# A change to a kernel

A Trainium2 kernel in raw Bass. Each change is traced through the code before it is run; then its result is given, and at the end why.

## The inputs

From the reference program:

~~~python
D_MODEL = 1024
BATCH = 1
SEQ = 1024
DEPTH = 1
DEC_BATCH = 8
DEC_SEQ = 4
PAST_LEN = 4096
PAGE_SIZE = 128
NSA_HEADS = 8
NSA_KV_HEADS = 2
NSA_GROUP = NSA_HEADS // NSA_KV_HEADS
HEAD_DIM = 64
CMP_BLOCK = 32
CMP_STRIDE = 16
CMP_HIDDEN = 2 * HEAD_DIM
SEL_BLOCK = 64
N_SEL = 16
WINDOW = 512
Q_BLOCK = 128
ROPE_THETA = 10000.0
HGRN_HEADS = 4
HGRN_DK = 128
HGRN_DV = 128
HGRN_CHUNK = 64
N_GROUPS = 4
EXPERTS_PER_GROUP = 8
N_EXPERTS = N_GROUPS * EXPERTS_PER_GROUP
TOP_K_EXPERTS = 2
D_EXPERT = 512
MOE_BLOCK = 128
NSA_WIDTH = NSA_HEADS * HEAD_DIM
KV_WIDTH = 2 * NSA_KV_HEADS * HEAD_DIM
HGRN_KW = HGRN_HEADS * HGRN_DK
HGRN_VW = HGRN_HEADS * HGRN_DV
IN_SPLITS = (NSA_WIDTH, KV_WIDTH, KV_WIDTH, KV_WIDTH, 3 * NSA_HEADS, HGRN_KW, HGRN_KW, HGRN_VW, HGRN_VW, D_MODEL, D_MODEL)
IN_WIDTH = sum(IN_SPLITS)
NORM_EPS = 1e-6
NEG = -1e9
BIG = 1e9
kernel_name = "nsa_hgrn2_hmoe_hybrid_step"
~~~

The reference program's inputs, by name, type and shape:

~~~text
x_prompt: float32 [1, 1024, 1024]
x_sample: float32 [8, 4, 1024]
cache_cmp_kv: float32 [1, 320, 128, 2, 2, 64]
cache_slc_kv: float32 [1, 320, 128, 2, 2, 64]
cache_win_kv: float32 [1, 8, 512, 2, 2, 64]
state_hgrn: float32 [1, 8, 4, 128, 128]
page_table: int32 [8, 32]
norm1: float32 [1, 1024]
w_in: float32 [1, 1024, 5400]
cmp_pe: float32 [1, 2, 32, 64]
cmp_w1: float32 [1, 2, 2048, 128]
cmp_b1: float32 [1, 2, 128]
cmp_w2: float32 [1, 2, 128, 64]
cmp_b2: float32 [1, 2, 64]
hgrn_lb_logits: float32 [2, 512]
hgrn_gnorm: float32 [1, 128]
w_proj_a: float32 [1, 512, 1024]
w_proj_b: float32 [1, 512, 1024]
w_out: float32 [1, 1024, 1024]
norm2: float32 [1, 1024]
w_router_group: float32 [1, 1024, 4]
b_router_group: float32 [1, 4]
w_router_expert: float32 [1, 4, 1024, 8]
b_router_expert: float32 [1, 4, 8]
w_exp_gate: float32 [1, 32, 1024, 512]
w_exp_up: float32 [1, 32, 1024, 512]
w_exp_down: float32 [1, 32, 512, 1024]
final_norm: float32 [1024]
~~~

## The kernel

This version passes the check below. Parts that the changes do not touch are left out, as marked.

~~~python
import math
from contextlib import ExitStack
import numpy as np
import concourse.bass as bass
from concourse import mybir
from concourse.alu_op_type import AluOpType as ALU
ACT = mybir.ActivationFunctionType
AX = mybir.AxisListType
F32 = mybir.dt.float32
I32 = mybir.dt.int32
U32 = mybir.dt.uint32
F32R = mybir.dt.float32r
# ... lines 13 to 16 left out
NSEQ, NNEW = 8, 4
NSMP = NSEQ * NNEW
QT = SEQ // P
NT = QT + 1
TPAD = NT * P
HD = 64
HEADS, KVH, GRP = 8, 2, 4
KVW = 2 * KVH * HD
# ... lines 25 to 27 left out
CBLK, CSTR = 32, 16
# ... lines 29 to 33 left out
SUB = 16
# ... lines 35 to 38 left out
NB = NE + NOVER
# ... lines 40 to 51 left out
class Kernel:
    def __init__(self, nc, ctx):
# ... lines 54 to 56 left out
        with ExitStack() as places:
            for name, words in (("ks", SEQ), ("kw", SEQ), ("qr", 2 * 4 * P)):
# ... lines 59 to 112 left out
    def sem(self, name):
        group = self.sems[self.stages % 2]
        if self.taken == len(group):
            group.append(self.ctx.enter_context(self.nc.semaphore(name)))
        self.taken += 1
        return group[self.taken - 1]
    def pin(self, eng):
        eng.sem_inc(self.pinned, 1)
# ... lines 121 to 164 left out
    def __init__(self, eng, sem, per=0, i=0):
        self.eng, self.sem, self.per, self.i, self.n = eng, sem, per, i, 0
# ... lines 167 to 174 left out
def bc(a, axis, n):
    u = a.unsqueeze(axis)
    shape = list(u.shape)
    shape[axis] = n
    return u.broadcast_to(shape)
# ... lines 180 to 242 left out
        step = Steps(dve, step_sem)
# ... lines 244 to 310 left out
def project(k, hT, w, out, wbuf, wsplit, z, before):
# ... lines 312 to 329 left out
    def vector(dve):
        dve.sem_inc(w_split, 2)
# ... lines 332 to 341 left out
    def tensor(pe):
        pe.sem_inc(multiplied, 2 * N)
# ... lines 344 to 355 left out
    def scalar(act):
        act.sem_inc(copied, BANKS)
        for u in range(2):
            act.sem_inc(stored[u], 16)
# ... lines 360 to 377 left out
def columns_rotary(k, d, res, hT, wbuf, wsplit, ident, rows_out, before):
# ... lines 379 to 399 left out
    def sync(sp):
# ... lines 401 to 416 left out
        for src, new_p, new_s in ((d["zn"][:, 512:512 + KVW], "cmp_p", "cmp_s"), (d["slc_rows"], "slc_p", "slc_s")):
            sp.dma_start(d[new_p], src[0:SEQ, :]).then_inc(rows_out, 16)
            sp.dma_start(d[new_s], src[SEQ:SEQ + NSMP, :]).then_inc(rows_out, 16)
# ... lines 420 to 422 left out
    def vector(dve):
        dve.sem_inc(w_split, 2)
        def split(i, u):
            n = 2 * i + u
            dve.wait_ge(w_loaded[u], 16 * i + 16)
            dve.wait_ge(multiplied, N * (n + 1))
            nc.vector.tensor_copy(high[:, u], wbuf[:, u]).then_inc(w_high, 1)
            dve.wait_ge(w_high, n + 1)
            nc.vector.tensor_tensor(low[:, u], wbuf[:, u], high[:, u].bitcast(F32), ALU.subtract).then_inc(w_split, 1)
        def rotary(t):
# ... lines 433 to 438 left out
            cos, sin = bc(tab[:, 0:H2], 1, NR), bc(tab[:, H2:HD], 1, NR)
# ... lines 440 to 454 left out
        with dve.Fori(0, NT) as i:
            split(i, 0)
            split(i, 1)
# ... lines 458 to 460 left out
        with dve.Fori(NT, rounds) as i:
            split(i, 0)
            split(i, 1)
    def tensor(pe):
        pe.sem_inc(multiplied, 2 * N)
# ... lines 466 to 502 left out
    def scalar(act):
        act.sem_inc(copied, BANKS)
        act.sem_inc(act_copied, 1)
        act.sem_inc(kv_stored, 32)
        for u in range(2):
            act.sem_inc(stored[u], 16)
# ... lines 509 to 520 left out
        def keep_queries(i):
            act.wait_ge(transposed, 2 * i + 1)
            nc.scalar.activation(res["qT"][:, :, tile(i)], ps[:, 6].rearrange("p (j n) -> p j n", j=4), ACT.Copy)
            nc.scalar.activation(res["qrT"][:, :, tile(i)], ps[:, 7].rearrange("p (j n) -> p j n", j=4), ACT.Copy
# ... lines 525 to 571 left out
class Compress:
    def __init__(self, k, d, name, halves, chunks, ident, ckT, cv, c0):
        self.k, self.d, self.ident, self.ckT, self.cv = k, d, ident, ckT, cv
# ... lines 575 to 584 left out
        self.kv_summed, self.ckv_ready, self.step = s("kv_summed"), s("ckv_ready"), s("c_step")
        self.c0_summed, self.c0_ready = s("c0_summed"), s("c0_ready")
    def sync_start(self, sp):
        d = self.d
        for to, src in ((self.w1, d["cmp_w1"].rearrange("p (c j n) -> p c j n", c=2, j=16)),
# ... lines 590 to 592 left out
            sp.dma_start(to, src).then_inc(self.params_loaded, 16)
    def pe_start(self, pe):
# ... lines 595 to 601 left out
        pe.sem_inc(self.hid_summed, 2)
        pe.sem_inc(self.kv_summed, 1)
    def dve_start(self, dve):
# ... lines 605 to 607 left out
        dve.sem_inc(self.dve_copied, 2)
        dve.sem_inc(self.hid_ready, 2)
        dve.sem_inc(self.ckv_ready, 1)
        self.k.nc.vector.memset(self.t, 0.0).then_inc(self.c0_ready, 1)
        dve.wait_ge(self.c0_ready, 2)
    def act_start(self, act):
        act.sem_inc(self.act_copied, 2)
    def turn(self, pe, it, c, source):
        nc, ps, n = self.k.nc, self.k.ps, self.n
        for s2 in range(8):
            m = c * 8 + s2
            pe.wait_ge(self.act_copied if m % 2 == 0 else self.dve_copied, it * 8 + m // 2 + 1)
            for h in range(KVH):
                for half in range(self.halves):
                    o = h * n + half * self.chunks
                    lo = ((c * KVH + h) * CSTR + 2 * s2) * HD
                    ins = nc.tensor.transpose(ps[:, s2 % 4, o:o + self.chunks], source(half)[:, lo:lo + P],
                                              self.ident[0:self.chunks, 0:self.chunks])
            ins.then_inc(self.chunks_transposed, 1)
    def hidden(self, pe, it, c, parts=(0, 1)):
# ... lines 628 to 633 left out
        for part in parts:
            for s2 in range(8):
                x = self.xT[:, c, s2].rearrange("p (h n) -> p h n", h=KVH)[:, :, part:part + n - 1]
                ins = nc.tensor.matmul(out, self.w1[:, c, part * 8 + s2], x,
                                       start=(part + s2 == 0), stop=(part + s2 == 8))
# ... lines 639 to 655 left out
    def copies(self, eng, it, c, pieces):
        nc, ps, w = self.k.nc, self.k.ps, KVH * self.n
        eng.wait_ge(self.hid_summed, it * 2 + c + 1)
        for s2 in pieces:
            eng.wait_ge(self.chunks_transposed, it * 16 + c * 8 + s2 + 1)
            if s2 % 2 == 0:
                nc.scalar.activation(self.xT[:, c, s2], ps[:, s2 % 4, 0:w], ACT.Copy).then_inc(self.act_copied, 1)
            else:
                nc.vector.tensor_copy(self.xT[:, c, s2], ps[:, s2 % 4, 0:w]).then_inc(self.dve_copied, 1)
# ... lines 665 to 672 left out
        step = Steps(dve, self.step, 6 + self.halves, it)
        step.n = 3 * c
# ... lines 675 to 687 left out
        step = Steps(dve, self.step, 6 + self.halves, it)
        step.n = 6
# ... lines 690 to 732 left out
class Ahead:
    def __init__(self, k, end):
        at = 28672
        self.kT = k.arena[:, at:at + KVH * 16 * P]
        at += KVH * 16 * P
        self.xc = shaped(k.arena[:, at:at + CHW], (2, CHW // 2))
        at += CHW
        self.pages, self.lane = k.arena[:, at:at + 2 * NSEQ], k.arena[:, at + 2 * NSEQ:at + 2 * NSEQ + 1]
        at += 2 * NSEQ + 1
        self.chunk_f, self.chunk = (shaped(k.arena[:, at + m * 6 * NSEQ:at + (m + 1) * 6 * NSEQ], (3, 2 * NSEQ)) for m in (0, 1))
        self.over = at + 12 * NSEQ
# ... lines 744 to 749 left out
    def rows(self, nc, d, to, b, c):
        for half in range(2):
            at = 2 * b + half
            nc.gpsimd.indirect_dma_start(
                to[:, half], None, d["cache_cmp"].rearrange("r (c n) -> (r c) n", c=2),
                bass.IndirectOffsetOnAxis(ap=self.chunk[:, c, at:at + 1].bitcast(I32), axis=0)).then_inc(self.xc_loaded[c], 16)
# ... lines 756 to 771 left out
def prompt_stage(k, d, res, stash, ident, ahead):
# ... lines 773 to 778 left out
    qr = [shaped(p, (2, 4, P)) for p in part("qr")]
# ... lines 780 to 789 left out
    sem = lambda what: k.sem(f"p_{what}")
# ... lines 791 to 859 left out
    def sync(sp):
# ... lines 861 to 870 left out
        for i in range(QT):
            sp.wait_ge(x_ready, i + 1)
            for kv in range(KVH):
                sp.dma_start(d["oaT"].rearrange("(a g n) t -> a n g t", a=KVH, g=GRP)[kv, :, :, i * P:(i + 1) * P],
                             x[kv * HD:(kv + 1) * HD, i % 2].rearrange("p (g n) -> p g n", g=GRP)
# ... lines 876 to 883 left out
        to = acc[:, i % 2, br]
# ... lines 885 to 895 left out
    def gpsimd(pool):
# ... lines 897 to 899 left out
        for name, first in (("qT", SEQ), ("qrT", SEQ), ("ksT", SEQ), ("kwT", SEQ + WINDOW)):
            nc.gpsimd.tensor_copy(stash[name], res[name][..., first:first + NSMP])
# ... lines 902 to 904 left out
    def tensor(pe):
# ... lines 906 to 919 left out
        def full(n, i, g, c):
            pe.wait_ge(q_high, i + 1)
            bank = bank_free(n)
            for br, b, count, col, _ in runs(i)[0][c]:
                for kv in range(KVH):
                    r = slice(kv * HD, (kv + 1) * HD)
                    key = (ks if br == SEL else kw)[0][r, b * P:(b + count) * P]
                    ins = nc.tensor.matmul(ps[:, bank + kv, col:col + count * P], qr[0][r, i % 2, g], key,
                                           start=True, stop=True)
            ins.then_inc(unit_ready, 1)
        def edge(n, i, br, b, place):
# ... lines 931 to 933 left out
            for g in range(4):
                for kv in range(KVH):
                    r = slice(kv * HD, (kv + 1) * HD)
                    out = ps[:, bank + kv, g * w:(g + 1) * w]
                    if br == CMP:
                        nc.tensor.matmul(out, res["qT"][r, g, i * P:(i + 1) * P], res["ckT"][r, 0:w],
                                         start=(g == 0), stop=False)
                    else:
                        nc.tensor.matmul(out, qr[0][r, i % 2, g], (ks if br == SEL else kw)[0][r, b * P:(b + 1) * P],
                                         start=(g == 0), stop=False)
            for kv in range(KVH):
                ins = nc.tensor.matmul(ps[:, bank + kv, 0:4 * w].rearrange("p (g n) -> p g n", g=4),
                                       masked(i, br, b), bc(identR[:, 0:w], 1, 4), start=False, stop=True)
# ... lines 947 to 951 left out
        def score(n, i, br, b):
# ... lines 953 to 959 left out
            rows = [slice(kv * HD, (kv + 1) * HD) for kv in range(KVH)]
            outs = [ps[:, bank + kv].rearrange("p (g n) -> p g n", g=4) for kv in range(KVH)]
            if br == CMP:
                for r, out in zip(rows, outs):
                    nc.tensor.matmul(out, res["ckT"][r, 0:P], res["qT"][r, :, i * P:(i + 1) * P],
                                     start=True, stop=False)
            else:
                for m, (a, q) in enumerate(((0, 0), (0, 1), (1, 0))):
                    for r, out in zip(rows, outs):
                        nc.tensor.matmul(out, key[a][r, b * P:(b + 1) * P], qr[q][r, i % 2],
# ... lines 970 to 972 left out
            if mask is not None:
                for out in outs:
                    ins = nc.tensor.matmul(out, identR, bc(mask, 1, 4), start=False, stop=True)
            ins.then_inc(unit_ready, 1)
        def values(s):
# ... lines 978 to 983 left out
            for kv in range(KVH):
                c = slice(kv * HD, (kv + 1) * HD)
# ... lines 986 to 1019 left out
    def scalar(act):
        nc.scalar.activation(ks[0], res["ksT"][:, 0:SEQ], ACT.Copy).then_inc(keys_high, 1)
        nc.scalar.activation(kw[0], res["kwT"][:, WINDOW:WINDOW + SEQ], ACT.Copy).then_inc(keys_high, 1)
        def stage(i):
            if i >= 2:
                act.wait_ge(unit_ready, number[scores[tile_end[i - 2]]] + 1)
            nc.scalar.activation(qr[0][:, i % 2], res["qrT"][:, :, i * P:(i + 1) * P], ACT.Copy).then_inc(q_high, 1)
# ... lines 1027 to 1052 left out
    def vector(dve):
        step = Steps(dve, step_sem)
# ... lines 1055 to 1062 left out
        for b in range(3):
            nc.vector.tensor_reduce(rows_of[:, 2, b:b + 1], row[:, :, b * GRP:(b + 1) * GRP], AX.XY, ALU.add)
            for kv in range(KVH):
                at = kv * HD + b * GRP
                nc.vector.tensor_reduce(rows_of[:, kv, b:b + 1], ident[:, at:at + GRP], AX.X, ALU.add)
        step(nc.vector.tensor_reduce(signs, row[:, :, 0:3 * GRP].rearrange("p a (b g) -> p g a b", g=GRP), AX.XY,
# ... lines 1069 to 1080 left out
        def stage(i):
            dve.wait_ge(q_high, i + 1)
            nc.vector.tensor_tensor(qr[1][:, i % 2], res["qrT"][:, :, i * P:(i + 1) * P], qr[0][:, i % 2].bitcast(F32),
# ... lines 1084 to 1086 left out
        def full(n, i, g, c):
            dve.wait_ge(unit_ready, n + 1)
            bank = 2 * (n % PAIRS)
            for br, b, count, col, place in runs(i)[0][c]:
                ins = nc.vector.tensor_reduce(parts[:, br - 1, place, :, g], ps[:, bank:bank + 2, col:col + count * P],
                                              AX.X, ALU.max)
            ins.then_inc(units_read, 1)
        def edge(n, i, br, b, place):
# ... lines 1095 to 1097 left out
            to = by_head(nm[:, i % 2])[:, :, 0:GRP] if br == CMP else parts[:, br - 1, place]
            nc.vector.tensor_reduce(to, banks, AX.X, ALU.max).then_inc(units_read, 1)
            if ("edge", i, br, b, place) == maxima_units(i)[0][-1]:
                dve.wait_ge(units_read, other_number[units[n]] + 1)
                for branch in (SEL, WIN):
                    own = parts[:, branch - 1, 0:maxima_units(i)[1][branch]].rearrange("p s a g -> p a g s")
                    ins = nc.vector.tensor_reduce(by_head(nm[:, i % 2])[:, :, branch * GRP:(branch + 1) * GRP], own,
                                                  AX.X, ALU.max)
                ins.then_inc(maxima_ready, 1)
        def diagonal(to, bank, sign):
            rows = bc(ps[:, bank, 0:P], 1, 4)
# ... lines 1109 to 1114 left out
        def finish(n, i, part):
# ... lines 1116 to 1119 left out
            elif part == 1:
                for kv in range(KVH):
                    to = scale[:, kv * HD:kv * HD + 3 * GRP].rearrange("p (b g) -> p b g", b=3)
# ... lines 1123 to 1126 left out
                for kv in range(KVH):
                    to = scale[:, kv * HD:kv * HD + 3 * GRP].rearrange("p (b g) -> p b g", b=3)
# ... lines 1129 to 1134 left out
            else:
# ... lines 1136 to 1142 left out
                dve.sem_inc(units_read, 1)
# ... lines 1144 to 1170 left out
def sample_stage(k, d, stash, ident, c0, ahead):
    nc, ps = k.nc, k.ps
    R, CN, J = KVH * GRP * NNEW, 2 * P, 4
# ... lines 1174 to 1188 left out
    q, qr = k.buf(NSEQ, R), k.buf(NSEQ, R)
    vnew, wnew = k.buf(P)[0:NNEW], k.buf(P)[0:NNEW]
    chunk = ahead.chunk
    p, pcT = k.buf(CN)[0:R], k.buf(2, R)
    cover, same, forced = k.buf(2, NBLK), k.buf(R)[0:R], k.buf(2, NBLK)[0:R]
    imp, score, top = k.buf(NBLK)[0:R], k.buf(3, NBLK)[0:R], k.buf(2, 8)[0:R]
    fold, spread = k.buf(R), k.buf(P)[0:R]
    mx, mask, pm, row, nb = k.buf(NBLK), k.buf(NBLK - 1), k.buf(2), k.buf(P)[0:2], k.buf(2)
    rowmax, out, st = k.buf(R)[0:2], k.buf(2 * P + 3), k.buf(8)[0:R]
    o = k.buf(2, 3, P)[0:R]
    sem = lambda what: k.sem(f"s_{what}")
    params_loaded, consts_loaded, masks_reset = sem("params_loaded"), sem("consts_loaded"), sem("masks_reset")
    w1_loaded, w1_high, w1_split = ahead.w1_loaded, sem("w1_high"), sem("w1_split")
# ... lines 1202 to 1207 left out
    kv_summed, ckT_ready, cv_ready, q_ready = sem("kv_summed"), sem("ckT_ready"), sem("cv_ready"), sem("q_ready")
    keys_turned, keys_copied = sem("keys_turned"), sem("keys_copied")
    scores_ready, scores_copied, win_read = sem("scores_ready"), sem("scores_copied"), sem("win_read")
    cmp_scores, cmp_max, cmp_exp, cmp_probs = sem("cmp_scores"), sem("cmp_max"), sem("cmp_exp"), sem("cmp_probs")
    cmp_turned, pcT_ready, imp_summed = sem("cmp_turned"), sem("pcT_ready"), sem("imp_summed")
    cmp_out_summed, cmp_out_read = sem("cmp_out_summed"), sem("cmp_out_read")
    imp_ready, same_summed = sem("imp_ready"), sem("same_summed")
    mask_ready, mask_spread, pm_ready, pm_turned = sem("mask_ready"), sem("mask_spread"), sem("pm_ready"), sem("pm_turned")
# ... lines 1216 to 1222 stand in the diff
    HID, SCORE, VALUE, SMALL = 4, 6, ps[:, 7, 0:256], ps[:, 7, 256:512]
    turns = [("x", j) for j in range(LEAD)]
    for b in range(NSEQ + 1):
        for n in range(PIECES):
            if b * PIECES + n + LEAD < NSEQ * PIECES and b < NSEQ:
                turns.append(("x", b * PIECES + n + LEAD))
# ... lines 1229 to 1234 left out
    def sync(sp):
        for to, src in ((w2, d["cmp_w2"].rearrange("p (c n) -> p c n", c=2)), (b2k, d["cmp_b2k"]),
                        (b2v, d["cmp_b2v"].partition_broadcast(P).rearrange("p o n -> p (o n)"))):
            sp.dma_start(to, src).then_inc(params_loaded, 16)
        sp.wait_ge(masks_reset, 1)
        for j in range(J):
            sp.dma_start(wmask[j * R:(j + 1) * R, NNEW:NNEW + P], d["smask"][:, j * P:(j + 1) * P]).then_inc(consts_loaded, 16)
        for at in (0, NNEW + P):
            sp.dma_start(wmask[0:R, at:at + NNEW], d["smask"][:, WINDOW:]).then_inc(consts_loaded, 16)
        for to, src in ((cover, d["cover"].rearrange("p (b n) -> p b n", b=2)), (same, d["same"]),
                        (forced, d["forced"].rearrange("p (b n) -> p b n", b=2))):
            sp.dma_start(to, src).then_inc(consts_loaded, 16)
# ... lines 1247 to 1251 left out
        for b in range(NSEQ):
# ... lines 1253 to 1256 left out
            for br in range(3):
                for h in range(KVH):
                    sp.dma_start(d["branches"][br, new(b), h * 256:(h + 1) * 256].rearrange("t (g n) -> g t n", g=GRP),
# ... lines 1260 to 1262 left out
    def gpsimd(pool):
        def cmp_rows(b, c):
            ahead.rows(nc, d, xc[c], b, c)
        def slc_rows(b):
            for half in range(2):
                at = 2 * b + half
                nc.gpsimd.indirect_dma_start(
                    xs_pair[b % 2][:, half], None, d["cache_slc"],
                    bass.IndirectOffsetOnAxis(ap=chunk[:, 2, at:at + 1].bitcast(I32), axis=0)
                ).then_inc(xs_loaded[b % 2], 16)
        def add_mask(b):
            pool.wait_ge(pm_ready, b + 1)
            for half in range(2):
                a = s[:, half * 512:(half + 1) * 512].rearrange("p (m a c) -> p m a c", m=4, c=4)
                block = bc(bc(mask[:, half * 32:(half + 1) * 32], 2, 4), 1, 4)
                nc.gpsimd.tensor_tensor(a, a, block, ALU.add).then_inc(masked, 1)
# ... lines 1279 to 1284 stand in the diff
            if b >= 2:
                pool.wait_ge(pv_summed, b - 1)
            slc_rows(b)
            pool.wait_ge(x_turned, PIECES * b)
            cmp_rows(b, 1)
            add_mask(b - 1)
        add_mask(NSEQ - 1)
    def tensor(pe):
# ... lines 1293 to 1304 left out
        def turn(j):
            b, c, s2 = of(j)
            if s2 == 0:
                pe.wait_ge(xc_loaded[c], 32 * b + 32)
            to = ps[:, bank_free("x", j)].rearrange("p (n h) -> p h n", h=KVH)
            for h in range(KVH):
                for half in range(2):
                    at = (h * CSTR + 2 * s2) * HD
                    ins = nc.tensor.transpose(to[:, h, half * P:(half + 1) * P], xc[c][:, half, at:at + P], ident)
# ... lines 1314 to 1321 stand in the diff
            for part in range(2):
                n = KVH * (CN - part)
                ins = split_matmul(nc, ps[:, HID + c, 0:n], [a[c][:, part * UNIT + s2] for a in w1],
                                   [a[:, j % NX, KVH * part:KVH * part + n] for a in (xh, xl)],
                                   start=(s2 + part == 0), stop=(s2 + part == UNIT))
            ins.then_inc(x_used, 1)
            if s2 == UNIT - 1:
                pe.wait_ge(x_used, j + 1)
                pe.sem_inc(hid_summed, 1)
        def keys_values(b, c):
# ... lines 1332 to 1334 left out
            if c == 1:
                pe.wait_ge(out_copied, b)
                pe.wait_ge(mask_read, b + 1)
# ... lines 1338 to 1347 left out
        def quarters(b, lo, keys):
            for j in range(J):
                ins = nc.tensor.matmul(ps[j * R:(j + 1) * R, SCORE, lo:lo + keys(j).shape[1]], qr[:, b], keys(j),
# ... lines 1351 to 1370 left out
        def window_scores(b):
            pe.wait_ge(keys_copied, 9 * b + 9)
            pe.wait_ge(scores_copied, 2 * b + 2)
            mine = slice(b * NNEW, (b + 1) * NNEW)
            quarters(b, NNEW, lambda j: wT[:, j * P:(j + 1) * P])
            quarters(b, 0, lambda j: stash["ksT"][:, mine])
            quarters(b, NNEW + P, lambda j: stash["kwT"][:, mine]).then_inc(scores_ready, 1)
        def scores_of_blocks(b):
            pe.wait_ge(ckT_ready, b + 1)
            if b == 0:
                pe.wait_ge(q_ready, 1)
            nc.tensor.matmul(SMALL[0:R, 0:SCMP], q[:, b], ckT[:, 0:SCMP], start=True, stop=True).then_inc(cmp_scores, 1)
        def turn_cmp_probs(b):
            pe.wait_ge(cmp_probs, b + 1)
            nc.tensor.transpose(SMALL[:, 0:R], p[:, 0:P], ident[0:R, 0:R])
            nc.tensor.transpose(SMALL[0:SCMP - P, R:2 * R], p[:, P:SCMP], ident[0:R, 0:R]).then_inc(cmp_turned, 1)
        def importance(b):
# ... lines 1388 to 1390 left out
            for n, rows in enumerate((P, SCMP - P)):
                ins = nc.tensor.matmul(SMALL[0:R, 0:NBLK], pcT[0:rows, n], cover[0:rows, n], start=(n == 0), stop=(n == 1))
            ins.then_inc(imp_summed, 1)
        def same_heads(b):
            pe.wait_ge(imp_ready, b + 1)
            nc.tensor.matmul(SMALL[0:R, 0:NBLK], same, imp, start=True, stop=True).then_inc(same_summed, 1)
        def spread_mask(b):
            if b == 0:
                pe.wait_ge(folds_ready, 1)
            pe.wait_ge(mask_ready, b + 1)
            nc.tensor.matmul(SMALL[:, 0:NBLK - 1], spread, score[:, 0, 0:NBLK - 1], start=True, stop=True
# ... lines 1402 to 1409 left out
        def cmp_out(b):
            pe.wait_ge(cv_ready, b + 1)
            pe.wait_ge(win_read, b + 1)
            for n, rows in enumerate((P, SCMP - P)):
                ins = nc.tensor.matmul(ps[0:R, SCORE, 0:P], pcT[0:rows, n], cv[0:rows, n * P:(n + 1) * P],
# ... lines 1415 to 1428 left out
        def values(b):
# ... lines 1430 to 1432 left out
            for n in range(8):
                for j in range(J):
                    at = (4 * j + n % 4) * KVW + P
                    nc.tensor.matmul(VALUE[j * R:(j + 1) * R, 0:P], pT[:, n, j * R:(j + 1) * R], xs[:, n // 4, at:at + P],
                                     start=(n == 0), stop=(n == 7 and j > 0))
            nc.tensor.matmul(VALUE[0:R, 0:P], pnT[:, 0, 0:R], vnew, start=False, stop=True)
            for j in range(J):
                nc.tensor.matmul(VALUE[j * R:(j + 1) * R, P:2 * P], pwT[:, j * R:(j + 1) * R], xw[:, j, P:KVW],
                                 start=True, stop=(j > 0))
            nc.tensor.matmul(VALUE[0:R, P:2 * P], pnT[:, 1, 0:R], wnew, start=False, stop=True).then_inc(pv_summed, 1)
        def fold_out(b):
            pe.wait_ge(out_copied, b + 1)
            pe.wait_ge(cmp_out_read, b + 1)
            nc.tensor.matmul(ps[0:R, SCORE, 0:2 * P + 3], fold, out, start=True, stop=True).then_inc(folded, 1)
        for j in range(LEAD):
            turn(j)
        for b in range(NSEQ + 1):
            for n in range(PIECES):
# ... lines 1451 to 1481 left out
                        turn_cmp_probs(b)
                    if n == 14:
                        importance(b)
                    if n == 15:
                        same_heads(b)
                        key_scores(b, 1)
# ... lines 1488 to 1494 stand in the diff
            act.wait_ge(x_turned, j + 1)
            if j >= NX:
                act.wait_ge(x_used, j - NX + 1)
            nc.scalar.activation(xh[:, j % NX], ps[:, bank("x", j)], ACT.Copy).then_inc(x_high, 1)
        def tanh(b, c):
            act.wait_ge(cubed, 2 * b + c + 1)
            nc.scalar.activation(t, t, ACT.Tanh, scale=math.sqrt(2.0 / math.pi) * 0.044715).then_inc(tanh_ready, 1)
        def copy_keys(b, g):
            if g == 0:
                act.wait_ge(scores_ready, 3 * b)
                act.wait_ge(w1_split, 2)
# ... lines 1506 to 1512 left out
        def exp_of_blocks(b):
            act.wait_ge(cmp_max, b + 1)
            nc.scalar.activation(p[:, 0:SCMP], SMALL[0:R, 0:SCMP], ACT.Exp, scale=ATT_SCALE, bias=st[:, 1:2],
# ... lines 1516 to 1525 left out
            for half in range(2):
                act.wait_ge(probs_turned, 3 * b + half + 1)
                nc.scalar.activation(flat(pT[:, 4 * half:4 * half + 4]), ps[:, bank("probs", b, half)], ACT.Copy
                                     ).then_inc(act_pT, 1)
        def copy_out(b):
# ... lines 1531 to 1538 stand in the diff
                if b < NSEQ and j + LEAD < NSEQ * PIECES:
                    copy_high(j + LEAD)
                if b:
                    if n == 1:
                        tanh(b - 1, 1)
                    if n == 5:
# ... lines 1545 to 1552 left out
                    if n == 12:
                        exp_of_blocks(b)
                        copy_scores(b, 0)
                    if n == 15:
                        copy_scores(b, 1)
                if b and n == 9:
# ... lines 1559 to 1581 stand in the diff
                dve.wait_ge(x_used, j - NX + 1)
            nc.vector.tensor_tensor(xl[:, j % NX], ps[:, bank("x", j)], xh[:, j % NX].bitcast(F32), ALU.subtract
                                    ).then_inc(x_low, 1)
        def cube(b, c):
            dve.wait_ge(hid_summed, 2 * b + c + 1)
            if 2 * b + c:
# ... lines 1588 to 1602 left out
        def values_of_blocks(b):
            dve.wait_ge(kv_summed, 2 * b + 2)
            dve.wait_ge(cmp_out_summed, b)
            for half in range(2):
                rows = min(P, SCMP - half * P)
                c = slice(half * P, (half + 1) * P)
# ... lines 1609 to 1611 left out
        def window(b):
# ... lines 1613 to 1618 left out
            nc.vector.tensor_reduce(mx[:, NBLK - 1:NBLK], s[:, 2 * 512:SELW], AX.X, ALU.max)
            nc.vector.tensor_reduce(pm[:, 1:2], s[:, SELW:ALLW], AX.X, ALU.max)
        def block_maxima(b, half):
            dve.wait_ge(scores_copied, 2 * b + half + 1)
            a = s[:, half * 512:(half + 1) * 512].rearrange("p (m a c) -> p a m c", m=4, c=4)
            step(nc.vector.tensor_reduce(mx[:, half * 32:(half + 1) * 32], a, AX.XY, ALU.max))
        def max_of_blocks(b):
            dve.wait_ge(cmp_scores, b + 1)
            step(nc.vector.tensor_reduce(st[:, 0:1], SMALL[0:R, 0:SCMP], AX.X, ALU.max))
# ... lines 1628 to 1633 left out
        def copy_cmp_probs(b):
            dve.wait_ge(cmp_turned, b + 1)
            nc.vector.tensor_copy(pcT[:, 0], SMALL[:, 0:R])
            nc.vector.tensor_copy(pcT[0:SCMP - P, 1], SMALL[0:SCMP - P, R:2 * R]).then_inc(pcT_ready, 1)
        def copy_importance(b):
            dve.wait_ge(imp_summed, b + 1)
            nc.vector.tensor_copy(imp, SMALL[0:R, 0:NBLK]).then_inc(imp_ready, 1)
        def choose(b):
# ... lines 1642 to 1644 left out
            step(nc.vector.tensor_tensor(score[:, 0], SMALL[0:R, 0:NBLK], forced[:, 0], ALU.mult))
# ... lines 1646 to 1651 left out
        def maxima(b):
            dve.wait_ge(mask_spread, b + 1)
            nc.vector.tensor_copy(mask, SMALL[:, 0:NBLK - 1]).then_inc(mask_read, 1)
            dve.wait_ge(mask_read, b + 1)
            step(nc.vector.tensor_tensor(mx[:, 0:NBLK - 1], mx[:, 0:NBLK - 1], mask, ALU.add))
            nc.vector.tensor_reduce(pm[:, 0:1], mx, AX.X, ALU.max).then_inc(pm_ready, 1)
        def rows_max(b):
            dve.wait_ge(pm_turned, b + 1)
            step(nc.vector.tensor_reduce(rowmax, SMALL[0:2, 0:P].rearrange("p (j r) -> p r j", j=J), AX.X, ALU.max))
            nc.vector.tensor_scalar(row.rearrange("p (j r) -> p j r", j=J), bc(rowmax, 1, J), -ATT_SCALE, None,
# ... lines 1662 to 1665 left out
        def copy_cmp_out(b):
# ... lines 1667 to 1669 left out
            nc.vector.tensor_copy(o[:, b % 2, 0], ps[0:R, SCORE, 0:P]).then_inc(cmp_out_read, 1)
# ... lines 1671 to 1674 left out
        def final(b):
            dve.wait_ge(folded, b + 1)
            step(nc.vector.tensor_copy(st[:, 3:6], ps[0:R, SCORE, 2 * P:2 * P + 3]))
            step(nc.vector.tensor_tensor(st[:, 4:5], st[:, 3:4], st[:, 4:5], ALU.add))
            step(nc.vector.tensor_scalar(st[:, 4:6], st[:, 4:6], 1e-30, None, ALU.max))
            step(nc.vector.reciprocal(st[:, 6:8], st[:, 4:6]))
            for br in (1, 2):
# ... lines 1682 to 1687 stand in the diff
            for n in range(PIECES):
# ... lines 1689 to 1694 stand in the diff
                        window(b - 1)
                        block_maxima(b - 1, 1)
                    if n == 1:
                        gelu(b - 1, 1)
                        maxima(b - 1)
                    if n == 2:
# ... lines 1701 to 1747 left out
def hgrn_prompt_stage(k, d, ident):
    nc, ps = k.nc, k.ps
    NS = P // SUB
    W = HH * P
    lower = Lower(k, d, "hp")
    G, GS = 4, 2 * SUB
# ... lines 1754 to 1760 left out
    S, osq, nlbc = k.buf(HH, P), k.buf(HH, P), k.buf(HH)
    R, Rl = k.buf(HH, QT, (G - 1) * NS), k.buf(HH, QT, G)
    reset, tri = k.buf(W), k.buf(P)
    ss, last = k.buf(2, 3, HH), k.buf(2, HH)
    sem = lambda what: k.sem(f"hp_{what}")
# ... lines 1766 to 1784 left out
    def sync(sp):
# ... lines 1786 to 1788 left out
        for to, src in ((reset, d["reset"]), (tri, d["tri"])):
            sp.dma_start(to, src).then_inc(consts, 16)
# ... lines 1791 to 1795 left out
        for u in range(2):
            sp.sem_inc(stored[u], 16)
# ... lines 1798 to 1803 left out
    def scalar(act):
# ... lines 1805 to 1816 left out
        for h in range(HH):
# ... lines 1818 to 1826 left out
            for part in (R, Rl):
# ... lines 1828 to 1847 left out
    def tensor(pe):
        pe.wait_ge(v_loaded, 16)
        def inside(i, u):
            for h in range(HH):
# ... lines 1852 to 1856 left out
                for a in range(2):
                    for g in range(G):
                        at = g * GS + a * SUB
                        ins = nc.tensor.matmul(ps[g * GS:(g + 1) * GS, u, h * P + at:h * P + at + SUB],
                                               near[:, h, bass.ds((i * G + g) * 3 * SUB + a * SUB, GS)],
                                               qh[:, h, bass.ds(i * P + at, SUB)], start=True, stop=True)
# ... lines 1863 to 1867 left out
        def outputs(eng, i, u, r, more):
# ... lines 1869 to 1872 left out
            for h in range(HH):
                c = slice(h * P, (h + 1) * P)
# ... lines 1875 to 1878 left out
            for h in range(HH):
                c = slice(h * P, (h + 1) * P)
# ... lines 1881 to 1887 left out
    def vector(dve):
        lower.vector(dve)
        step = Steps(dve, step_sem)
        step(nc.vector.tensor_scalar(nlbc, lower.lbc, -1.0, None, ALU.mult))
        nc.vector.memset(flat(S), 0.0).then_inc(S_ready, 1)
        dve.sem_inc(o_ready, 2)
# ... lines 1894 to 1899 left out
        for h in range(HH):
# ... lines 1901 to 1918 left out
            step(nc.vector.tensor_tensor(R[:, h].rearrange("p t (g n) -> p t g n", g=G - 1), bc(middles, 2, G - 1),
# ... lines 1920 to 1922 left out
            r = R[:, h].rearrange("p t a -> p (t a)")
            nc.vector.tensor_scalar(r, r, 0.0, None, ALU.min).then_inc(diffs_ready, 1)
        dve.wait_ge(q_sigmoid, 1)
        step(nc.vector.scalar_tensor_tensor(out=flat(q), in0=flat(sg_q), scalar=DK ** -0.5, in1=flat(q),
                                            op0=ALU.mult, op1=ALU.mult))
# ... lines 1928 to 1936 left out
        def factors(i, u):
            for h in range(HH):
                t = qh[:, h, tile(i)].rearrange("p (n s) -> p n s", s=SUB)
                r = R[:, h, bass.ds(i, 1)].rearrange("p o (g n) -> p (o g) n", g=G - 1)
                nc.vector.tensor_tensor(qR[:, u, h].rearrange("p (g n s) -> p g n s", g=G - 1, s=SUB), bc(t, 1, G - 1),
# ... lines 1942 to 1951 left out
        def one_tile(eng, i, u, r, more):
            dve.wait_ge(att_ready, i + 1)
            nc.vector.tensor_tensor(att[:, u], ps[:, u].rearrange("p (h n) -> p h n", h=HH), bc(tri, 1, HH), ALU.mult
# ... lines 1955 to 1970 left out
            for h in range(HH):
                c = slice(h * P, (h + 1) * P)
# ... lines 1973 to 1980 left out
def merge_stage(k, d, ident, route):
# ... lines 1982 to 2007 left out
    S = k.buf(HH, NSEQ, DK)
# ... lines 2009 to 2011 left out
    rows = slice(SEQ, SEQ + N)
    sem = lambda what: k.sem(f"m_{what}")
# ... lines 2014 to 2026 left out
    sem = lambda what: k.sem(f"hs_{what}")
# ... lines 2028 to 2039 left out
    gates_of = lambda j: (j % KD, slice(0, 2 * W3) if j < KD else slice(2 * W3, NTOK))
    width = lambda j: 2 * W3 if j < KD else W3
    def sync(sp):
# ... lines 2043 to 2077 left out
        sp.sem_inc(x2_stored, 16)
        sp.sem_inc(h2_stored, 16)
# ... lines 2080 to 2088 left out
    def gpsimd(pool):
        pool.wait_ge(v_loaded, 32)
        pool.wait_ge(consts, 48)
        for h in range(HH):
            ins = nc.gpsimd.tensor_tensor(vm[:, h], bc(v[:, h], 1, NSEQ),
# ... lines 2094 to 2103 left out
    def scalar(act):
# ... lines 2105 to 2108 left out
        for to, src in ((flat(v), d["zh"][rows, 0:512]), (flat(hg), d["zh"][rows, 512:1024])):
            act.dma_start(to, src).then_inc(v_loaded, 16)
        for to, src in ((reset, d["reset4"]), (tri, d["blocktri"]), (seqmask, d["seqmask"])):
            act.dma_start(to, src).then_inc(consts, 16)
# ... lines 2113 to 2148 left out
        for to, src in ((wr, d["w_router"].rearrange("p (c n) -> p c n", c=KD)),
# ... lines 2150 to 2152 left out
            act.dma_start(to, src).then_inc(weights, 16)
# ... lines 2154 to 2160 left out
        act.sem_inc(h2T_ready, 1)
# ... lines 2162 to 2181 left out
    def tensor(pe):
# ... lines 2183 to 2262 left out
        pe.sem_inc(projected, 4)
        pe.sem_inc(h2_turned, 1)
# ... lines 2265 to 2295 left out
    def vector(dve):
# ... lines 2297 to 2300 left out
        step = Steps(dve, step_sem)
# ... lines 2302 to 2338 left out
        def masked():
            dve.wait_ge(kl_turned, 1)
            step(nc.vector.tensor_copy(flat(klT), ps[0:N, 5]))
            nc.vector.tensor_tensor(att, ps[0:N, 4, 0:HH * N].rearrange("p (h n) -> p h n", h=HH), bc(tri, 1, HH),
# ... lines 2343 to 2346 left out
        def squares():
# ... lines 2348 to 2350 left out
            nc.vector.tensor_reduce(ss[:, 0], osq, AX.X, ALU.add).then_inc(o_summed, 1)
# ... lines 2352 to 2366 left out
        def merge(n):
# ... lines 2368 to 2370 left out
            for s in range(2):
                at = g * W3 if g < 2 else 0
                ins = nc.vector.tensor_tensor(tmp[:, n % 2, s], ps[:, 2 * (n % 2) + s, 0:W3],
                                              m[:, part(n) % 2, s, at:at + W3], ALU.mult)
# ... lines 2375 to 2399 left out
        dve.sem_inc(x2_ready, 2)
        dve.sem_inc(logits_read, 1)
        def norm(t, u):
# ... lines 2403 to 2405 left out
            for half in range(2):
                c = slice(512 * half, 512 * half + 512)
# ... lines 2408 to 2416 left out
        def router(t):
# ... lines 2418 to 2433 left out
            step(nc.vector.tensor_reduce(e8, sel.rearrange("p g e -> p e g"), AX.X, ALU.add))
# ... lines 2435 to 2456 left out
def dispatch_stage(k, d, route, gather, blocks):
    nc, ps = k.nc, k.ps
    iota, valid, before, ones = k.buf(NE), k.buf(NT), k.buf(P), k.buf(P)
    hot, a, rank = k.buf(2, NT, NE), k.buf(NT, NE), k.buf(NT, NE)
    tmp, r, lim = k.buf(2, NT, NE), k.buf(2, NT), k.buf(EPG)
    more, upto, start, one = k.buf(NE), k.buf(NE), k.buf(NE), k.buf(NE)
# ... lines 2463 to 2470 left out
    def sync(sp):
        for to, src in ((iota, d["iota"][:, 0:NE]), (valid, d["valid"]), (before, d["before"]), (lim, d["limits"]),
                        (tbl, d["block_ids"]), (token, d["token_ids"])):
            sp.dma_start(to if to is not token else to.bitcast(I32), src).then_inc(consts, 16)
# ... lines 2475 to 2491 left out
    def vector(dve):
        step = Steps(dve, step_sem)
# ... lines 2494 to 2500 left out
        for n in range(2):
            ins = nc.vector.tensor_tensor(hot[:, n], bc(iota, 1, NT), route[:, :, n:n + 1].broadcast_to(shape),
# ... lines 2503 to 2518 left out
        step(nc.vector.tensor_reduce(r, tmp, AX.X, ALU.add))
        step(nc.vector.tensor_tensor(cmp_e, count.unsqueeze(2).broadcast_to([P, NE, 8]), bc(lim, 1, NE), ALU.is_gt))
        step(nc.vector.tensor_reduce(more, cmp_e, AX.X, ALU.add))
        step(nc.vector.tensor_tensor_scan(upto, one, more, 0.0, ALU.mult, ALU.add))
        step(nc.vector.tensor_tensor(start, upto, more, ALU.subtract))
        step(nc.vector.tensor_tensor(cmp_b, bc(upto, 1, NOVER), iota[:, 0:NOVER].unsqueeze(2)
                                     .broadcast_to([P, NOVER, NE]), ALU.is_le))
        step(nc.vector.tensor_reduce(tbl[:, NE:NB], cmp_b, AX.X, ALU.add))
# ... lines 2527 to 2530 left out
        for n in range(2):
            ins = nc.vector.tensor_tensor(cmp_r[:, n], r[:, n].unsqueeze(2).broadcast_to([P, NT, 8]), bc(lim, 1, NT),
                                          ALU.is_ge)
        step(ins)
        step(nc.vector.tensor_reduce(rb, cmp_r, AX.X, ALU.add))
        for n in range(2):
            ins = nc.vector.tensor_tensor(tmp[:, n], hot[:, n], bc(start, 1, NT), ALU.mult)
        step(ins)
        step(nc.vector.tensor_reduce(alt, tmp, AX.X, ALU.add))
# ... lines 2540 to 2551 left out
        step(nc.vector.scalar_tensor_tensor(out=r, in0=rb, scalar=-float(P), in1=r, op0=ALU.mult, op1=ALU.add))
        step(nc.vector.scalar_tensor_tensor(out=alt, in0=blk, scalar=float(P), in1=r, op0=ALU.mult, op1=ALU.add))
        step(nc.vector.scalar_tensor_tensor(out=scat, in0=r, scalar=float(NB + 1), in1=blk, op0=ALU.mult,
                                            op1=ALU.add))
# ... lines 2556 to 2561 left out
def experts_stage(k, d, ident, blocks):
# ... lines 2563 to 2571 left out
    src, index = k.buf(NB + 1), k.buf(2)
# ... lines 2573 to 2595 left out
    def sync(sp):
        sp.dma_start(src.bitcast(I32), d["source"].rearrange("(p n) o -> p (n o)", p=P)).then_inc(src_loaded, 16)
# ... lines 2598 to 2608 left out
        def step(eng, before, block, after):
            if after:
                load(GATE, *after)
                load(UP, *after)
            load(DOWN, *block)
        each_block(sp, first, step, lambda eng, block: None)
    def gpsimd(pool):
        pool.wait_ge(src_loaded, 16)
        with pool.Fori(0, rounds(pool)) as i:
            for u in range(2):
                n = 2 * i + u
                pool.wait_ge(x_turned, n + 1)
                nc.gpsimd.tensor_copy(index[:, u:u + 1].bitcast(I32), src[:, bass.ds(n, 1)].bitcast(I32)
# ... lines 2622 to 2627 left out
    def tensor(pe):
        for m in range(3):
            pe.sem_inc(summed[m], 2)
        pe.sem_inc(x_turned, 2)
# ... lines 2632 to 2674 left out
        def step(eng, before, block, after):
            gate(*block)
            turn_hid(*before)
            up(*block)
            if after:
                turn(*after)
            down(*before)
# ... lines 2682 to 2685 left out
    def scalar(act):
        act.sem_inc(y_read, 1)
        for u in range(2):
            act.sem_inc(stored[u], 16)
        def weight_high(m, n, u, r):
            act.wait_ge(loaded[m][u], 16 * r + 16)
            act.wait_ge(summed[m], n + 2)
            for half in range(2):
                c = slice(half * HALF, (half + 1) * HALF)
# ... lines 2695 to 2721 left out
        def step(eng, before, block, after):
            sigmoid(*block)
            copy_hid(*before)
            if after:
                weight_high(GATE, *after)
                copy_x(*after)
                weight_high(UP, *after)
            store(*before)
            weight_high(DOWN, *block)
# ... lines 2731 to 2737 left out
    def vector(dve):
        dve.sem_inc(x_split, 1)
        dve.sem_inc(hidT_split, 1)
        dve.sem_inc(gate_read, 1)
        dve.sem_inc(hid_ready, 1)
        def weight_low(m, n, u, r):
            for half in range(2):
                c = slice(half * HALF, (half + 1) * HALF)
# ... lines 2746 to 2776 left out
        def step(eng, before, block, after):
            gated(*block)
            split_hid(*before)
            if after:
                weight_low(GATE, *after)
            hidden(*block)
            if after:
                split_x(*after)
                weight_low(UP, *after)
            weight_low(DOWN, *block)
# ... lines 2787 to 2790 left out
def combine_stage(k, d, route, gather, rows_out):
    nc = k.nc
    G = NT // 3
# ... lines 2794 to 2798 left out
        k.sem(f"f_{w}") for w in ("step", "summed", "squared", "rooted", "y_ready", "stored"))
# ... lines 2800 to 2824 left out
        step = Steps(dve, step_sem)
# ... lines 2826 to 2843 left out
def build(nc, d, upto=99):
    with ExitStack() as ctx:
        d = {**d, "oaT": nc.dram_tensor("scratch_oaT", (HEADS * HD, SEQ), F32, kind="Internal").ap()}
        k = Kernel(nc, ctx)
        ident = k.keep(P)
        rows_out = ctx.enter_context(nc.semaphore("kv_rows_stored"))
        route, gather, blocks = k.keep(NT, 4), k.keep(2, NT), k.keep(NB + 2)
        stash = {"qT": k.keep(4, NSMP), "qrT": k.keep(4, NSMP), "ksT": k.keep(NSMP), "kwT": k.keep(NSMP)}
        c0 = k.keep(2)
        top = k.high
        res = {"qT": k.keep(4, TPAD), "qrT": k.keep(4, TPAD), "ksT": k.keep(TPAD), "kwT": k.keep(WINDOW + TPAD),
# ... lines 2855 to 2858 left out
        stages = [
            lambda: (release(k, attention), projections_stage(k, d, res, ident, rows_out, top)),
            lambda: prompt_compress_stage(k, d, res, ident, c0),
            lambda: prompt_stage(k, d, res, stash, ident, ahead),
            lambda: (release(k, top), sample_stage(k, d, stash, ident, c0, ahead)),
# ... lines 2864 to 2908 left out
    same = ((r[:, None] % NNEW == r[None] % NNEW) & (r[:, None] // 16 == r[None] // 16)).astype(f)
# ... lines 2910 to 2933 left out
def laid_out(inputs, np):
# ... lines 2935 to 2938 left out
    q = w[:, :512].reshape(D, KVH, GRP, HD).transpose(0, 2, 1, 3).reshape(D, 512)
# ... lines 2940 to 2989 left out
~~~

## The check

Each version is built for the chip and then run in the instruction-level simulator with its race detector on. The run must end, and the outputs must be finite and agree with the reference within bounds. A version can fail by a data race, a semaphore race, a deadlock, NaN or inf, wrong values, a read of memory that it has not written, or a refusal by the build. The simulator fills memory that was never written with NaN and refuses most reads of bytes that still belong to an earlier tile.

## Change 1, to the kernel above

~~~diff
--- before.py
+++ after.py
@@ -1216,7 +1216,7 @@
     row_ready, row_turned, nb_ready, masked = sem("row_ready"), sem("row_turned"), sem("nb_ready"), sem("masked")
     probs_ready, probs_turned, act_pT, dve_pT = sem("probs_ready"), sem("probs_turned"), sem("act_pT"), sem("dve_pT")
     pv_summed, out_copied, folded, out_ready = sem("pv_summed"), sem("out_copied"), sem("folded"), sem("out_ready")
-    folds_ready, mask_read = sem("folds_ready"), sem("mask_read")
+    folds_ready, mask_read, q_zeroed = sem("folds_ready"), sem("mask_read"), sem("q_zeroed")
     flat = lambda a: a.rearrange("p a n -> p (a n)")
     new = lambda b: bass.ds(b * NNEW + SEQ, NNEW)
     of = lambda j: (j // PIECES, j // UNIT % 2, j % UNIT)
@@ -1279,6 +1279,17 @@
         cmp_rows(0, 1)
         slc_rows(0)
         nc.gpsimd.memset(wmask, NEG).then_inc(masks_reset, 1)
+        nc.gpsimd.memset(q, 0.0)
+        nc.gpsimd.memset(qr, 0.0).then_inc(q_zeroed, 1)
+        pool.wait_ge(q_zeroed, 1)
+        for to, src in ((q, stash["qT"]), (qr, stash["qrT"])):
+            for h in range(KVH):
+                r = slice(h * HD, (h + 1) * HD)
+                for g in range(GRP):
+                    at = h * GRP * NNEW + g * NNEW
+                    ins = nc.gpsimd.tensor_copy(to[r, :, at:at + NNEW],
+                                                src[r, g, :].rearrange("p (b t) -> p b t", t=NNEW))
+        ins.then_inc(q_ready, 1)
         for b in range(1, NSEQ):
             pool.wait_ge(x_turned, PIECES * (b - 1) + UNIT)
             cmp_rows(b, 0)
@@ -1314,8 +1325,8 @@
             ins.then_inc(x_turned, 1)
         def hidden(j):
             b, c, s2 = of(j)
-            if j == 0:
-                pe.wait_ge(w1_split, 2)
+            if b == 0 and s2 == 0:
+                pe.wait_ge(w1_split, c + 1)
             pe.wait_ge(x_low, j + 1)
             if s2 == 0 and b:
                 pe.wait_ge(cubed, 2 * b + c - 1)
@@ -1488,7 +1499,7 @@
                 if b and n == 9:
                     values(b - 1)
     def scalar(act):
-        for c in range(2):
+        def weights_high(c):
             act.wait_ge(w1_loaded, 16)
             nc.scalar.activation(w1[0][c], w1_raw[:, c], ACT.Copy).then_inc(w1_high, 1)
         def copy_high(j):
@@ -1531,8 +1542,10 @@
             act.wait_ge(pv_summed, b + 1)
             act.wait_ge(probs_ready, 3 * b + 3)
             nc.scalar.activation(out[:, 0:2 * P], VALUE, ACT.Copy).then_inc(out_copied, 1)
+        weights_high(0)
         for j in range(LEAD):
             copy_high(j)
+        weights_high(1)
         for b in range(NSEQ + 1):
             for n in range(PIECES):
                 j = PIECES * b + n
@@ -1559,23 +1572,14 @@
                     copy_out(b - 1)
     def vector(dve):
         step = Steps(dve, dve_step)
-        for c in range(2):
+        def split(c):
             dve.wait_ge(w1_high, c + 1)
             nc.vector.tensor_tensor(w1[1][c], w1_raw[:, c], w1[0][c].bitcast(F32), ALU.subtract
                                     ).then_inc(w1_split, 1)
-        nc.vector.memset(q, 0.0)
-        nc.vector.memset(qr, 0.0)
-        nc.vector.tensor_reduce(fold, ident.rearrange("p (j r) -> p r j", j=J), AX.X, ALU.add)
-        step(nc.vector.tensor_copy(spread.rearrange("p (j r) -> p j r", j=J), bc(ident[0:R, 0:R], 1, J)))
-        dve.sem_inc(folds_ready, 1)
-        for to, src in ((q, stash["qT"]), (qr, stash["qrT"])):
-            for h in range(KVH):
-                r = slice(h * HD, (h + 1) * HD)
-                for g in range(GRP):
-                    at = h * GRP * NNEW + g * NNEW
-                    ins = nc.vector.tensor_copy(to[r, :, at:at + NNEW],
-                                                src[r, g, :].rearrange("p (b t) -> p b t", t=NNEW))
-        ins.then_inc(q_ready, 1)
+        def folds():
+            nc.vector.tensor_reduce(fold, ident.rearrange("p (j r) -> p r j", j=J), AX.X, ALU.add)
+            step(nc.vector.tensor_copy(spread.rearrange("p (j r) -> p j r", j=J), bc(ident[0:R, 0:R], 1, J)))
+            dve.sem_inc(folds_ready, 1)
         def copy_low(j):
             dve.wait_ge(x_high, j + 1)
             if j >= NX:
@@ -1682,6 +1686,7 @@
                 ins = nc.vector.tensor_scalar(o[:, b % 2, br], ps[0:R, SCORE, (br - 1) * P:br * P], st[:, 5 + br:6 + br],
                                               None, ALU.mult)
             ins.then_inc(out_ready, 1)
+        split(0)
         for j in range(LEAD):
             copy_low(j)
         for b in range(NSEQ + 1):
@@ -1689,6 +1694,10 @@
                 j = PIECES * b + n
                 if b < NSEQ and j + LEAD < NSEQ * PIECES:
                     copy_low(j + LEAD)
+                if j == 1:
+                    split(1)
+                if j == 4:
+                    folds()
                 if b:
                     if n == 0:
                         cube(b - 1, 1)
~~~

### Trace

1. The diff, hunk by hunk.
- Semaphores: `q_zeroed` is taken from the stage's group beside `mask_read`.
- Pool queue: after the `wmask` memset come two memsets (`q`, `qr`), a wait on `q_zeroed`, 16 copies from `stash["qT"]` and `stash["qrT"]`, and the `q_ready` increment.
- PE `hidden`: `w1_split >= 2` at j = 0 becomes `w1_split >= c + 1` at b = 0, s2 = 0.
- ACT: the loop of two high-half copies becomes `weights_high(c)`, called with 0 before the `LEAD` copies and with 1 after them.
- DVE: the loop of two splits becomes `split(c)`. The memsets and query copies leave this queue. `fold` and `spread` move into `folds()`.
- DVE calls: `split(0)` before the lead, `split(1)` at j = 1, `folds()` at j = 4.

2. Are the weights complete when PE reads them? The operands are `a[c][:, part * UNIT + s2] for a in w1`, so trip j touches only its own c. `of(j)` gives c = `j // UNIT % 2`. With eight trips per c and sixteen per sequence, j = 0 gives (0,0,0) and waits for 1; j = 7 gives (0,0,7) with no new wait and still c = 0; j = 8 gives (0,1,0) and waits for 2; j = 16 has b = 1 and follows both waits on the same queue. Increment 1 of `w1_split` comes from `split(0)` and increment 2 from `split(1)`, both on DVE in that order, so the value 1 can only mean c = 0. `split(c)` itself follows `dve.wait_ge(w1_high, c + 1)`, which covers the ACT copy of the same c. PE's weights are covered.

3. Can the beginning stall? ACT: `weights_high(0)` raises `w1_high` to 1, needing only `w1_loaded >= 16`. DVE: `split(0)` raises `w1_split` to 1, then `copy_low(0)` needs `x_high >= 1`. ACT `copy_high(0)` needs `x_turned >= 1`, given by PE's lead loop of `turn(j)`. Neither the high nor the low copies of the lead need the second weight half. ACT then reaches `weights_high(1)`, `w1_high` = 2. PE `hidden(0)` has `w1_split` 1 and `x_low` 1 and proceeds; even a copy that waits on `x_used` is therefore fed. No cycle at the start.

4. Trips around j = 1. DVE at j = 0 does `copy_low(LEAD)`, at j = 1 `copy_low(LEAD + 1)`, then `split(1)`. The second copy needs `x_high >= LEAD + 2`, from ACT's own j = 1 trip. PE's j = 8 wait is seven trips away and `x_turned`, `x_high` for LEAD + 1 do not depend on it. ACT has another waiter, however: `copy_keys` at g = 0 does `act.wait_ge(w1_split, 2)`. If `copy_keys(0, 0)` were issued at n = 0, ACT would wait for `split(1)`, DVE would wait for `x_high` LEAD + 2, and neither would move. At n = 1 after `copy_high(j + LEAD)`, or later, it closes. The calling line is among lines 1545 to 1552 or nearby and is left out. `copy_high(j + LEAD)` is printed first in each trip, so only the n = 0 place stalls. This remains open as a possible hang.

5. Does something now overwrite `w1_raw[:, 1]` before `split(1)` reads it? The explicit `w1_split >= 2` in `copy_keys` looks like exactly such a guard, and it still asks for both. DVE's other loop work (`cube`, `values_of_blocks`, maxima) follows `split(1)` in queue order. ACT's `tanh` needs `cubed`, hence DVE after `split(1)`. ACT's `xh` writes were never ordered after the splits in the older version, so they gained no new exposure. `copy_low` writes `xl` for the first LEAD + 2 trips before `split(1)`; whether `xl` shares bytes with `w1_raw` is in unseen allocation lines.

6. The Pool memsets. Do the copies overwrite zeros that have landed? `memset(qr, 0.0).then_inc(q_zeroed, 1)` followed by `pool.wait_ge(q_zeroed, 1)` waits for all eight cores on `qr`. The `q` memset carries no increment; each core works its share in queue order, so all cores completing the second implies they completed the first. The Trainium skill's GPSIMD page says a following Pool instruction needs a semaphore wait only where it reads partitions another core wrote; here the copy goes `src[r]` to `to[r]` with equal partitions as well. Both protections hold.

7. The copies themselves. For h = 0, g = 0: partitions 0 to 63, columns 0 to 3 of each of eight sequences; source `src[0:64, 0, :]` as (8, 4). For h = 1, g = 3: partitions 64 to 127, at = 16 + 12 = 28, columns 28 to 31 of 32. Shapes are [64, 8, 4] on both sides. Operands are in SBUF only, legal for Pool. The remaining columns per half are zero from the memset. The 16 copies touch disjoint bytes. `ins.then_inc(q_ready, 1)` sits on the last copy, and the per-core queue covers the fifteen before it. `stash` was written by Pool in the prompt stage, an earlier stage, and this stage read it before too.

8. Who reads `q` and `qr`? `scores_of_blocks(0)` waits `q_ready >= 1` before reading `q`. `qr` is read by `quarters`, through `key_scores` and `window_scores`. Formerly DVE finished the copies before `copy_low(0)`, so `x_low` ordered them for PE as well; that hidden order is gone, and only the `q_ready` wait counts. `key_scores(b, 1)` is at n = 15, after `turn_cmp_probs`, which needs probabilities from `scores_of_blocks(b)`; those are covered, and so is `window_scores`, which needs `scores_copied` 2. `key_scores(0, 0)` is in left-out lines. ACT issues `exp_of_blocks(b)` before `copy_scores(b, 0)` at n = 12, which agrees with block scores first on PE but does not prove it. Even so, Pool's copies need nothing from this stage but their own zeroing and run many trips ahead; a detector could still report it.

9. Does Pool hold anything back? The new block waits only for its own memset and precedes `wait_ge(x_turned, UNIT)` for b = 1. Its neighbours write `xc`, `xs`, `wmask`, different buffers. No cycle.

10. `folds()`. `fold` and `spread` read `ident` alone. The reduce precedes the stepped copy, and `step` waits before `dve.sem_inc(folds_ready, 1)`, so both are complete when the value rises. `Steps` counts as it is traced, so a later place in a Python-unrolled loop keeps increments and waits matched. The reader `spread_mask(0)` waits `folds_ready >= 1` and needs `mask_ready`, produced by DVE well after j = 4. `fold_out` comes after that. Ordered.

11. `q_zeroed`: one producer, one increment, one wait. It takes one semaphore of the group; the total cannot be formed from the printed lines. Dropping the memsets and copies from DVE leaves no wait behind on that queue.

12. Weighing: no fault is certain. The largest open point is the place of `copy_keys(0, 0)` against j = 1 (a hang), then `key_scores(0, 0)` before `q_ready` (a race). The riskiest new access is PE's read of `qr` written by Pool, closed for the printed readers by `pe.wait_ge(q_ready, 1)` in `scores_of_blocks`. The weight halves are guarded by `pe.wait_ge(w1_split, c + 1)`. The forecast is that the version will pass.

Verdict before the run: it passes the check (chance of passing: 79 in 100).

### Result

The version failed with a data race.

~~~text
RaceCondition: Serialization hazard (Pool instruction with Q7 core 4 reading SBUF partitions 64-79 then Pool instruction with Q7 core 0 reading SBUF partitions 64-79): the earlier instruction completes at semaphore $106 >= 32 and engine Pool has only waited for $106 >= 0 when the current instruction issues; two Q7 cores both reading, or both writing, the same 16 SBUF partitions at the same time can corrupt data and hang the Pool engine (seen on trn2 hardware). Make the Pool engine wait for the earlier instruction's completion before it issues the current one.
Earlier instruction:
I-14931 :  PL DMACopy out=[dt.float32@arena_set+15360:[[53120, 128], [1, 2048]]] in=[dt.float32@in_cache_cmp_set:[[2048, 5120], [1, 2048]], dt.int32@arena_set+36946:[[53120, 128], [1, 1]], R[Pool_last_index_14929]] queue=qPoolDynamic mode=Copy oob_is_err=True cce_op=AluOpType.bypass single_packet=False ant_dge_precooked=False  update:S[s_xc_loaded1]+=16
Current instruction:
I-14946 :  PL TensorCopy out=[dt.float32@arena_set+3449105:[[53120, 64], [32, 8], [1, 4]]] in=[dt.float32@arena_set+3452439:[[53120, 64], [1, 32]]] 
~~~

## Trying a fix

The message pairs I-14931, a row gather of `cmp_rows(0, 1)` whose Q7 core 4 reads its offsets on partitions 64-79, with I-14946, a copy whose core 0 reads partitions 64-79. Source 3452439 and destination 3449105 divided by 53120 both give row 64: it is an `h = 1` copy. Pool counts cores from the operand's start, so `r = slice(h * HD, (h + 1) * HD)`, moved there by the change, sets this off. The gather completes at $106 >= 32; Pool waited for 0. Other gathers and memsets before and after lack such a wait too. A repair can wait on both sides or keep each core on its own partitions. Starting every operand at partition 0 does the latter for all neighbours: copy 128 rows for `h = 1`, then zero the upper columns of rows 0 to 63.

~~~diff
--- before.py
+++ after.py
@@ -1285,10 +1285,13 @@
         for to, src in ((q, stash["qT"]), (qr, stash["qrT"])):
             for h in range(KVH):
-                r = slice(h * HD, (h + 1) * HD)
+                r = slice(0, (h + 1) * HD)
                 for g in range(GRP):
                     at = h * GRP * NNEW + g * NNEW
                     ins = nc.gpsimd.tensor_copy(to[r, :, at:at + NNEW],
                                                 src[r, g, :].rearrange("p (b t) -> p b t", t=NNEW))
-        ins.then_inc(q_ready, 1)
+        ins.then_inc(q_zeroed, 1)
+        pool.wait_ge(q_zeroed, 2)
+        nc.gpsimd.memset(q[0:HD, :, GRP * NNEW:R], 0.0)
+        nc.gpsimd.memset(qr[0:HD, :, GRP * NNEW:R], 0.0).then_inc(q_ready, 1)
         for b in range(1, NSEQ):
             pool.wait_ge(x_turned, PIECES * (b - 1) + UNIT)
~~~

Every Pool operand in the block now starts at partition 0, so core 4 alone serves partitions 64-79, as in the gathers. The last 128-row copy raises `q_zeroed` to 2, and the zeroing follows all copies; `q_ready` follows the zeroing, so the final values match the old ones. The new overlapping writes are ordered by that wait. Still open are left-out places of `key_scores(0, 0)` and `copy_keys(0, 0)`, which could show a second fault. A pass is more likely. Chance of passing: 77 in 100.

The patched version passed the check.

The run confirms that starting each operand at partition 0 clears the report; it is simulated, not a chip run. The patch cures the fault and keeps the queries on Pool, at the price of two more memsets and one wait. "memsets before and after lack such a wait too" is false: `q_zeroed` covers those before, and none follows. Waits on `xc_loaded[1]` and `xs_loaded[0]` before the copies and on `q_ready` after them are another possible repair, which was not run. Whether a gather issued ahead by an earlier stage would need a wait too rests on left-out lines.

## Why change 1 failed

Two Q7 cores must not both read, or both write, the same 16 partitions at once. The rule comes from the message, which gives data corruption and a hanging Pool engine on trn2; the Trainium skill's GPSIMD page warns of reading what another core wrote. Before the change these copies ran on `nc.vector`, which has no Q7 cores, and the Pool operands printed for this stage started at partition 0.

The trace in hindsight. Step 9 fell short: "Its neighbours write `xc`, `xs`, `wmask`, different buffers" is true, but it compares destinations only. It never asked which core serves which partitions, and it skipped the index reads of `chunk`. Step 12 therefore named the wrong access as the riskiest: it was a Pool copy beside a gather, not PE's read of `qr`.

Step 6 shares the error. Equal partitions of source and destination in one copy say nothing about a neighbour that starts elsewhere. Between the full-height memsets and the h = 1 copies the `q_zeroed` wait was the needed protection, not a second one, so "Both protections hold" overstated it. The "only" that step 6 ascribes to the page is not there, and the message's rule also covers two reads and two writes.

Step 5 said that ACT's `xh` writes "were never ordered after the splits". That does not hold from j = NX on: there the older version's `x_used` wait followed PE's wait for `w1_split` 2. This did not cause the failure.

Step 4's possible hang did not occur in the patched version, which keeps `split(1)` at j = 1. Step 8's possible race over `qr` was not reported there either, though `q_ready` now comes after two more memsets.

To carry over. When work moves onto the Pool queue and its operands start at another partition than a neighbour's, map each operand to cores from its own start. Compare that with every uncompleted Pool neighbour, before and after, index reads of indirect DMAs included. Where two cores would both read, or both write, the same 16 partitions, look for a wait between the two instructions that covers the earlier one's completion, or choose starts that keep each core on its own partitions, such as one start for every operand.
